# A change to a kernel

A Trainium2 kernel in raw Bass. Each change is traced through the code before it is run; then its result is given, and at the end why.

## The inputs

From the reference program:

~~~python
D_MODEL = 1024
BATCH = 1
SEQ = 512
DEPTH = 1
CHUNK = 64
MIX_WIDTH = D_MODEL
LRU_WIDTH = MIX_WIDTH // 2
ATT_WIDTH = MIX_WIDTH - LRU_WIDTH
LRU_BLOCKS = 8
LRU_BLOCK_W = LRU_WIDTH // LRU_BLOCKS
CONV_W = 4
LRU_C = 8.0
ATT_HEADS = 8
ATT_HEAD_DIM = ATT_WIDTH // ATT_HEADS
Q_BLOCK = 128
D_FF = -(-8 * D_MODEL // (3 * 256)) * 256
IN_COLS = 2 * LRU_WIDTH + 3 * ATT_WIDTH
EPS = 1e-6
GRID_W = 64
HEAD_DIM = 64
NA_HEADS = 8
NA_KH_MAX = 8
NA_KW = 16
NA_QBLK = 16
NA_BAND = 2 * NA_KW
NA_W = NA_HEADS * HEAD_DIM
GQA_HEADS = 8
GQA_KV_HEADS = 2
GQA_QBLK = 128
ROPE_THETA = 10000.0
GQA_Q_W = GQA_HEADS * HEAD_DIM
GQA_KV_W = GQA_KV_HEADS * HEAD_DIM
MEM_TOKENS = 256
MEM_HEADS = 4
MEM_HEAD_DIM = 128
MEM_W = MEM_HEADS * MEM_HEAD_DIM
N_BRANCH = 3
BRANCH_WIDTH = 512
GATE_W = N_BRANCH * D_MODEL
IN_W = 3 * NA_W + GQA_Q_W + 2 * GQA_KV_W + MEM_W + GATE_W
N_EXPERTS = 16
EC_CAPACITY_FACTOR = 2
D_FF_EXPERT = 1024
LN_EPS = 1e-5
RMS_EPS = 1e-6
NEG_INF = -1e30
def setup_inputs(seed=0):
    out = dict(first_inputs(seed))
    for name, value in second_inputs(seed + 1).items():
        if name != "x":
            out[name + "_2"] = value
    return out
def setup_inputs(seed=0):
    import zlib
    import numpy as np
    out = dict(_drawn_inputs(seed))
    spreads = {}
    factors = {'b_rg': 8.0,
     'b_ig': 8.0,
     'b_gate_2': 8.0,
     'na_rpb_2': 28.167,
     'gqa_q_gain_2': 8.0,
     'gqa_k_gain_2': 8.0,
     'ln2_b_2': 2.751}
    for name, (base, spread) in spreads.items():
        noise = np.random.default_rng([zlib.crc32(name.encode()), seed]).standard_normal(out[name].shape)
        drawn = base * np.exp(spread * noise) if base else spread * noise
        out[name] = __import__('jax').numpy.asarray(drawn.astype(out[name].dtype))
    for name, factor in factors.items():
        out[name] = (out[name] * factor).astype(out[name].dtype)
    return out
~~~

## The kernel

This version passes the check below. Parts that the changes do not touch are left out, as marked.

~~~python
from contextlib import ExitStack
import numpy as np
import concourse.bass as bass
from concourse import mybir
P = 128
S = 512
D = 1024
KT = D // P
TT = S // P
UC = 256
DFF = 2816
E = 16
CAP = 64
DFE = 1024
M = 256
# ... lines 16 to 22 stand in the diff
F32R = mybir.dt.float32r
U32 = mybir.dt.uint32
ALU = mybir.AluOpType
ACT = mybir.ActivationFunctionType
AX = mybir.AxisListType.X
C_ID, C_LT, C_NEG, C_NAM, C_ONE, C_TC = 0, 128, 256, 384, 480, 608
# ... lines 29 to 33 left out
class Step:
    def __init__(self, kind, counts, after=None, kw=None, dst=None, src=None,
                 u=None, w=None, c0=0, K=KT, mode=None, evac=None, nt=S, row0=0, who=(), r0=0,
                 dh=None, dl=None, nf=0, T=TT, k0=0, cols=UC, scale=None, perm=False, f32=False, const=1.0, n0=0,
                 d=0, grow=None, rows=None,
                 att=None, h=0, half=0, n=0, hs=(), qt=(), nkt=(), a=None):
        self.kind, self.counts, self.after, self.kw, self.dst, self.src = kind, counts, after, kw, dst, src
        self.u, self.w, self.c0, self.K, self.mode, self.evac = u, w, c0, K, mode, evac
        self.nt, self.row0, self.who, self.r0 = nt, row0, who, r0
        self.dh, self.dl, self.nf, self.T, self.scale = dh, dl, nf, T, scale
        self.perm, self.f32, self.const, self.n0 = perm, f32, const, n0
        self.d, self.grow, self.rows = d, grow, rows
        self.k0, self.cols = k0, cols
# ... lines 47 to 50 left out
    at = {}
    for st in plan:
        st.at = dict(at)
# ... lines 54 to 57 left out
def build(nc, x, w_in, w_out, w_ffn_in, w_ffn_out, mem, w_in2, w_memkv, w_branch, w_out2, w_router,
# ... lines 59 to 61 left out
    def at(name, kb, shape, dt=F32):
        return nc.alloc_sbuf_tensor_at(name, shape, dt, offset=base + int(kb * 1024), align_bytes=32)
    def sem(name):
        return ctx.enter_context(nc.semaphore(name))
# ... lines 66 to 92 left out
    GQT = at("GQT", 88, [P, TT, 512])
    R0 = 96.5
    LR = at("LR", R0 + 40, [P, 4, S])
    MEMT = at("MEMT", R0 + 40, [P, 2, D])
# ... lines 97 to 103 stand in the diff
    YAH = at("YAH", R0 + 40, [P, 4, S], F32R)
    FG = at("FG", R0 + 16, [P, 2, S])
    FP = at("FP", R0 + 20, [P, 2, S])
    VB = at("VB", R0 + 32, [P, 4, 2, 512])
    QG = at("QG", R0 + 16, [P, 4, S])
    KG = at("KG", R0 + 24, [P, 2, S])
# ... lines 110 to 122 stand in the diff
    ST = at("ST", 181, [P, 128])
    MKT = at("MKT", 181.5, [P, 4, M])
    MV = at("MV", 185.5, [P, 2, 512])
    PB = at("PB", 189.5, [P, 2, 2, S])
# ... lines 127 to 133 left out
    SLOT = at("SLOT", 0.5625, [P, TT, E])
    CHO = at("CHO", 1, [P, 2, TT, E], F32R)
    CSUM = at("CSUM", 1.5, [P, 2, TT, E])
# ... lines 137 to 141 left out
    XS = [at(f"XS{i}", kb, [P, KT, QE, CAP]) for i, kb in enumerate((8, 48))]
# ... lines 143 to 145 left out
    YHM = at("YHM", 40, [P, D], F32R)
    YLM = at("YLM", 44, [P, D], F32R)
    YH7 = at("YH7", 8, [P, D], F32R)
    YL7 = at("YL7", 12, [P, D], F32R)
    JUNK = at("JUNK", 48, [P, 4, 512])
    IOTA = at("IOTA", 205.5, [P, S])
    GCOL = at("GCOL", 180.8125, [P, E // 2])
    ICOL = at("ICOL", 180.875, [P, E // 2])
    IDR = at("IDR", 180, [P, P], F32R)
    LN2R = at("LN2R", 0, [P, 2, D])
# ... lines 156 to 160 left out
    LGT = at("LGT", 15.5, [P, TT, E])
    X2H = at("X2H", 64, [P, TT, D], F32R)
    X2L = at("X2L", 80, [P, TT, D], F32R)
    ps = [ctx.enter_context(nc.psum_tensor(f"bank{i}", [P, 512], F32)) for i in range(8)]
# ... lines 165 to 171 stand in the diff
    def vec(c, n=1):
        return VEC[:, c:c + n]
# ... lines 174 to 180 stand in the diff
    consts_in, vec_in, mem_in, rows_in, b48_in, xre_in, out_in, bd_in, bd0, moe_in = (
        sem(n) for n in "consts_in vec_in mem_in rows_in b48_in xre_in out_in bd_in bd0 moe_in".split())
    xd = nc.dram_tensor("x_saved", (S, D), F32, kind="Internal").ap().rearrange("(t p) d -> p t d", p=P)
    win_rpb = nc.dram_tensor("win_rpb", (16, 120, 48), F32, kind="Internal").ap()
    win_in = sem("win_in")
    rows2_in = sem("rows2_in")
    wr_in = sem("wr_in")
    lnc_in = sem("lnc_in")
    late_in = sem("late_in")
    def wait(e, name, values, less=0):
        v = values.get(name, 0) - less
        if v > 0:
            e.wait_ge(s[name], v)
# ... lines 194 to 197 left out
    def add(kind, counts, **kw):
        st = Step(kind, counts, **kw)
        plan.append(st)
        return st
    def unit(w, c0, K, mode, evac, dst=None, src="x", nt=S, row0=0, k0=0, split=0, **kw):
# ... lines 203 to 244 left out
    def tx(src, dh, dl, nf, T, scale=None, perm=False, f32=False, const=1.0, **kw):
# ... lines 246 to 299 left out
    rms(X, XN, D, ready=x_in)
    tx(XN, XH, XL, KT, TT, scale=V_GMIX, feeds="x", by_token=True)
# ... lines 302 to 355 left out
    rms(X, XN, D, after=plan[-1])
    memv(0)()
    tx(XN, XH, XL, KT, TT, scale=V_GFFN, feeds="x")
# ... lines 359 to 415 left out
    tx(GQT, QG, None, 4, TT, f32=True, const=0.125, loose=True)
# ... lines 417 to 424 left out
    fill = {0: small[0:2], **{i: [f] for i, f in enumerate(small[2:], 1)}}
    ml = attention("mem", 4, 2, fill, lambda i: gl)
    def msplit(f0, n):
        add("msplit", dict(ms_hi=n, ms_lo=n), n0=f0, n=n)
# ... lines 429 to 440 left out
    for k0 in (0, 4):
        for j in range(2):
            unit(w_out2[0], 512 * j, 4, "wide", "accX" if k0 else "mixX", k0=k0, row0=P * k0,
# ... lines 444 to 450 stand in the diff
    for st, r in results:
        a += st.who[r] == "act"
        d += st.who[r] == "dve"
# ... lines 454 to 470 left out
    class Chain:
        def __init__(self, e, name):
            self.e, self.s, self.n = e, sem(name), 0
        def link(self, ins):
            ins.then_inc(self.s, 1)
            self.n += 1
            self.e.wait_ge(self.s, self.n)
# ... lines 478 to 539 left out
    def rotate(engine, link, t, two, i, factors, op):
        xn = rope_views()[0]
        for n, col in enumerate(factors):
            f = CST[:, col + 32 * t:col + 32 * t + 32].unsqueeze(1).to_broadcast([P, 10, 32])
# ... lines 544 to 548 left out
        return engine.tensor_tensor(kk[:, :, i::2], two[:, 0, 8:10], two[:, 1, 8:10], op)
    def tokens_first(st, f, bank, dst):
        t, g = divmod(f, 2)
        return bank.rearrange("p (f c) -> p f c", c=P), dst[:, 4 * g:4 * g + 4, t * P:t * P + P]
# ... lines 553 to 559 stand in the diff
    YB = [SB] * (E // 2 - 1) + [[LIN[2], PV]]
    FB = [LIN[0:2], [LIN[2], PV], TR, SB]
    gu_v = w_gu[0].rearrange("e (k p) f -> p (e k) f", p=P)
    dn_v = w_down[0].rearrange("e (i p k) d -> p (e i) (k d)", k=2, p=P)
    todo = [("G", 0)]
    for g in range(1, E // 2):
        todo += [("G", g), ("D", g - 1)]
    todo.append(("D", E // 2 - 1))
    order = [(kind, g, c) for kind, g in todo for c in range(16 if kind == "G" else 8)]
    chunks = len(order)
    ringed = [n for n in range(chunks) if n not in ONCE]
    place_of = {n: r for r, n in enumerate(ringed)}
    def ring_place(n):
        return place_of.get(n)
    def weight(n, f):
        r = ring_place(n)
        return ONCE[n][f // 1024][:, f % 1024:f % 1024 + 512] if r is None else RING[r % RS][:, f:f + 512]
    LAST = E // 2 - 1
    FIN = (0, 2, 3, 1)
    last_in = [sem(f"last_in{h}") for h in range(2)]
    row_half, fsc, fct = sem("row_half"), sem("fsc"), sem("fct")
    def scattered_last(t, h):
        return 7 + h if t == FIN[-1] else 3 * h + FIN.index(t) + 1
    def experts_sp(sp):
        def load(n):
            (kind, g, c), r = order[n], ring_place(n)
            if kind == "G":
                src = gu_v[:, 8 * (2 * g + c % 2) + c // 2, :]
            else:
                src = dn_v[:, (2 * g + c % 2) * 4 + c // 2, :]
            if r is not None:
                sp.dma_start(RING[r % RS][:, :], src).then_inc(ring_in[r % RS], 16)
                return
            for h in range(2):
                if n == AFTER_LOGITS and h:
                    sp.wait_ge(s["lg2"], 1)
                sp.dma_start(ONCE[n][h][:, :], src[:, 1024 * h:1024 * h + 1024]).then_inc(once_in[n], 16)
        wait(sp, "pv", total)
        for r in (2, 3, 4, 8, 9, 10):
            load(ringed[r])
        wait(sp, "ms_hi", total)
        wait(sp, "ms_lo", total)
        for r in (5, 6, 7):
            load(ringed[r])
        wait(sp, "w_lo", total)
# ... lines 605 to 611 stand in the diff
        for n in ringed[RS:-2]:
            slot_free(n)
            load(n)
        for h in range(2):
            for n in (chunks - 2, chunks - 1):
                if h == 0:
                    slot_free(n)
                src = dn_v[:, (2 * LAST + n % 2) * 4 + 3, :].rearrange("p (k d) -> p k d", k=2)
                slot = RING[ring_place(n) % RS][:, :].rearrange("p (k d) -> p k d", k=2)
                c = slice(512 * h, 512 * h + 512)
                sp.dma_start(slot[:, :, c], src[:, :, c]).then_inc(last_in[h], 16)
        for done, n, t in ((s["fnr"], 1, 0), (s["fnr"], 2, 3), (s["fnrm"], 2, 1), (s["fnr"], 3, 2)):
            sp.wait_ge(done, n)
            sp.dma_start(out[0].rearrange("(t p) d -> t p d", p=P)[t], X[:, t, :]).then_inc(out_in, 16)
# ... lines 626 to 632 stand in the diff
                                    ALU.subtract).then_inc(s["x2l"], 1)
        pool.wait_ge(spread, 4)
        for i, t in enumerate((0, 3, 2)):
            pool.wait_ge(s["ftn"], i + 1)
            nc.gpsimd.tensor_tensor(X[:, t, :], X[:, t, :], LN2R[:, 1, :], ALU.add).then_inc(s["fnr"], 1)
    def experts_act(act, chain):
        A = nc.scalar.activation
        act.preload_act_table_set("exp_and_others")
        wait(act, "pv", total)
        act.dma_start(IOTA[:, :], consts[:, C_IOTA:C_IOTA + S]).then_inc(moe_in, 16)
        act.wait_ge(lnc_in, 32)
        for k in range(0, KT, 2):
            act.wait_ge(s["xt_ps"], k + 1)
            A(X2T[:, k, :], TX8[k][:, :], ACT.Identity, scale=LNC[:, 0, k:k + 1],
              bias=LNC[:, 1, k:k + 1]).then_inc(s["xtA"], 1)
        act.wait_ge(s["lgp"], 1)
        A(LGP[:, :], PV[:, :], ACT.Copy).then_inc(s["lgc"], 1)
        act.wait_ge(s["lgs"], 1)
        A(LGT[:, :, :], LGT[:, :, :], ACT.Exp).then_inc(s["afp"], 1)
        for t in range(EARLY, TT):
            if t < TT - 1:
                act.wait_ge(s["t1A"], t + 1)
            else:
                act.wait_ge(s["t1D"], 1)
            A(X2H[:, t, :], X[:, t, :], ACT.Copy).then_inc(s["x2h"], 1)
        act.wait_ge(s["af"], 1)
        A(RTOK[:, :, 1:1 + E], LGT[:, :, :], ACT.Copy).then_inc(s["rtok"], 1)
        for c in (0, 33):
            A(RTOK[:, :, c:c + 1], CST[:, C_TC:C_TC + TT].unsqueeze(2), ACT.Copy).then_inc(s["rtok"], 1)
        A(LTR[:, :], CST[:, C_LT:C_LT + P], ACT.Identity, scale=-1.0,
          bias=CST[:, C_ONE:C_ONE + 1]).then_inc(s["rtok"], 1)
        A(ONR[:, :], ones, ACT.Copy).then_inc(s["rtok"], 1)
        def outputs(g):
            act.wait_ge(s["colg"], g // 2 + 1)
            if g and g < LAST:
                act.wait_ge(sct, 8 * g)
            dst = YH7 if g == LAST else YHM
            for h in range(2):
# ... lines 671 to 676 stand in the diff
        def tokens(p, batches):
            for d in (2 * j + i for j in batches for i in range(2)):
                act.wait_ge(gth, 4 * p + d // 2 + 1)
                bank = SB[d // 2 % 2][:, d % 2 * 256:d % 2 * 256 + 256]
                A(XS[p % 2][:, d, :, :], bank.rearrange("p (e c) -> p e c", e=QE), ACT.Identity,
                  scale=LNC[:, 0, d:d + 1], bias=LNC[:, 1, d:d + 1]).then_inc(xsc, 1)
        def gated(g):
            act.wait_ge(used, 16 * g + 16 + 8 * max(g - 1, 0))
            if g:
                act.wait_ge(tp, 2 * g)
# ... lines 687 to 694 stand in the diff
                  ACT.Copy).then_inc(hc, 1)
        tokens(0, range(4))
        for kind, g in todo:
            if kind == "D":
                if g == LAST:
                    act.preload_act_table_set("sqrt_and_others")
                else:
                    act.wait_ge(used, 16 * g + 32 + 8 * g + 8)
                outputs(g)
# ... lines 704 to 709 stand in the diff
                    act.wait_ge(acc, 8 * (LAST - 2) + 2 * t + 2)
                    A(X2H[:, t, :], X[:, t, :], ACT.Copy).then_inc(s["x2h"], 1)
                for q in range(4):
# ... lines 713 to 715 left out
        def root(t):
            act.wait_ge(s["fms"], (0, 3, 1).index(t) + 1)
            A(ST[:, 4 + t:5 + t], ST[:, 97 + 2 * t:98 + 2 * t], ACT.Sqrt,
              bias=CST[:, C_EPS5:C_EPS5 + 1]).then_inc(s["fsd"], 1)
        def scaled(t, turn):
            act.wait_ge(fct, turn)
            A(X[:, t, :], X[:, t, :], ACT.Copy, scale=ST[:, 8 + t:9 + t]).then_inc(s["ftn"], 1)
        mean, part, square = ST[:, 100:101], ST[:, 72:74], ST[:, 74:77]
        for h in range(2):
            act.wait_ge(fsc, scattered_last(2, h))
            ins = A(JUNK[:, h, :], FB[2][h][:, :], ACT.Identity, scale=1.0 / D, accum_out=part[:, h:h + 1])
# ... lines 727 to 733 left out
        A(ST[:, 6:7], square[:, 2:3], ACT.Sqrt, scale=1.0 / D, bias=CST[:, C_EPS5:C_EPS5 + 1]).then_inc(s["fsd"], 1)
# ... lines 735 to 739 left out
    def experts_dve(dve, chain):
        V, link = nc.vector, chain.link
        for k in range(1, KT, 2):
            dve.wait_ge(s["xt_ps"], k + 1)
            V.tensor_scalar(X2T[:, k, :], TX8[k][:, :], LNC[:, 0, k:k + 1], LNC[:, 1, k:k + 1], ALU.mult,
                            ALU.add).then_inc(s["xtD"], 1)
        dve.wait_ge(s["lg2"], 1)
        lg = LIN[0][:, 0:TT * E].rearrange("p (t e) -> p t e", e=E)
        link(V.tensor_reduce(ST[:, 0:4], lg, AX, ALU.max))
        V.tensor_tensor(LGT[:, :, :], lg, ST[:, 0:4].unsqueeze(2).to_broadcast([P, TT, E]),
                        ALU.subtract).then_inc(s["lgs"], 1)
        dve.wait_ge(s["afp"], 1)
        link(V.tensor_reduce(ST[:, 4:8], LGT[:, :, :], AX, ALU.add))
        link(V.reciprocal(ST[:, 8:12], ST[:, 4:8]))
        V.tensor_tensor(LGT[:, :, :], LGT[:, :, :], ST[:, 8:12].unsqueeze(2).to_broadcast([P, TT, E]),
                        ALU.mult).then_inc(s["af"], 1)
        dve.wait_ge(s["ixp"], 1)
# ... lines 757 to 765 left out
        V.tensor_reduce(THR[:, :], VMX[:, :], AX, ALU.min).then_inc(s["top"], 1)
        dve.wait_ge(s["rtok"], 1)
        V.tensor_tensor(RTOK[:, :, 1 + E:1 + 2 * E], LGT[:, :, :], RTOK[:, :, 1:1 + E].bitcast(F32),
                        ALU.subtract).then_inc(s["rtok"], 1)
        dve.wait_ge(s["ixp"], 2)
        least = LIN[1][:, 0:E].unsqueeze(1).to_broadcast([P, TT, E])
        V.tensor_tensor(CHO[:, 0], LGT[:, :, :], least, ALU.is_gt)
        V.tensor_tensor(CHO[:, 1], LGT[:, :, :], least, ALU.is_equal).then_inc(s["top"], 1)
        dve.wait_ge(s["ixp"], 3)
# ... lines 775 to 778 left out
        def one_hot_tokens(p):
            for u in range(0, TT, 2):
                V.tensor_tensor(OHT[:, u:u + 2, :].rearrange("p t (e c) -> p t e c", c=CAP),
                                SLOT[:, u:u + 2, QE * p:QE * p + QE].unsqueeze(3).to_broadcast([P, 2, QE, CAP]),
                                IOTA[:, 1:1 + CAP].unsqueeze(1).unsqueeze(1).to_broadcast([P, 2, QE, CAP]),
                                ALU.is_equal).then_inc(oht, 1)
        def slot_columns(p):
            dve.wait_ge(s["cols"], p + 1)
            link(V.tensor_copy(GX[:, :, :], TR[1][:, 0:68].rearrange("p (j c) -> p j c", j=2)))
            V.tensor_copy(ICOL[:, 2 * p:2 * p + 2], GX[:, :, 0])
            for e in range(2):
# ... lines 790 to 792 left out
                ins = V.tensor_tensor(GCOL[half, 2 * p:2 * p + 2], gx[:, c:c + 37:36], gx[:, c + E:c + E + 37:36],
                                      ALU.add)
            ins.then_inc(s["colg"], 1)
            dve.wait_ge(s["colg"], p + 1)
        one_hot_tokens(0)
        slot_columns(0)
        def outputs(g):
            hi, lo = (YH7, YL7) if g == LAST else (YHM, YLM)
            for h in range(2):
                dve.wait_ge(yh, 2 * g + h + 1)
                c = slice(512 * h, 512 * h + 512)
                V.scalar_tensor_tensor(lo[:, c], YB[g][h][:, :], GCOL[:, g:g + 1],
                                       hi[:, c].bitcast(F32), ALU.mult, ALU.subtract).then_inc(yl, 1)
# ... lines 806 to 820 stand in the diff
                gated(x)
                if x % 2 and x < LAST:
                    slot_columns(x // 2 + 1)
                if x % 2 == 0 and x < LAST - 1:
# ... lines 825 to 830 stand in the diff
                        accumulate(x, k)
            if idx + 1 < len(todo) and todo[idx + 1][0] == "D":
                slots_of(todo[idx + 1][1])
        def moments(t):
# ... lines 835 to 838 left out
            V.bn_aggr(ST[:, 96 + 2 * t:98 + 2 * t],
                      ST[:, 48 + 12 * t:60 + 12 * t].rearrange("p (i c) -> p i c", i=2)).then_inc(s["fms"], 1)
            dve.wait_ge(s["fms"], (0, 3, 1).index(t) + 1)
        def centred(t, turn):
            for h in range(2):
                c = slice(512 * h, 512 * h + 512)
                dst = FB[t][h][:, :] if t == FIN[-1] else X[:, t, c]
# ... lines 846 to 848 left out
            dve.wait_ge(s["fsd"], turn)
            return V.reciprocal(ST[:, 8 + t:9 + t], ST[:, 4 + t:5 + t])
        dve.wait_ge(spread, 4)
# ... lines 852 to 858 left out
        for h in range(2):
            c = slice(512 * h, 512 * h + 512)
            V.scalar_tensor_tensor(X[:, 1, c], FB[1][h][:, :], ST[:, 9:10], LN2R[:, 1, c],
                                   ALU.mult, ALU.add).then_inc(s["fnrm"], 1)
    def experts_pe(pe):
        T = nc.tensor
        for name in ("o", "p", "ptA", "ptD", "tx_hi", "tx_lo"):
            wait(pe, name, total)
        def transposed(k, t):
            return T.transpose(TX8[k][:, t * P:t * P + P], X[:, t, k * P:k * P + P], ident)
        def features_made(k):
            pe.wait_ge(s["xtD" if k % 2 else "xtA"], k // 2 + 1)
        for t in range(TT - 1):
            pe.wait_ge(s["t1A"], t + 1)
            for k in range(4):
                transposed(k, t)
        for name in ("evA", "evD"):
            wait(pe, name, total)
# ... lines 877 to 879 left out
        pe.wait_ge(s["t1D"], 1)
        for k in range(KT - 1):
            transposed(k, TT - 1).then_inc(s["xt_ps"], 1)
# ... lines 883 to 885 left out
        ins.then_inc(s["xt_ps"], 1)
        pe.wait_ge(s["wrp"], 1)
# ... lines 888 to 891 left out
        ins.then_inc(s["lgp"], 1)
        pe.wait_ge(s["lgc"], 1)
        for t in range(TT):
            ins = T.matmul(LIN[0][:, E * t:E * t + E], LGP[:, t * P:t * P + P], SEL[:, :], start=True, stop=True)
        ins.then_inc(s["lg2"], 1)
        pe.wait_ge(s["af"], 1)
# ... lines 898 to 900 left out
        ins.then_inc(s["ixp"], 1)
        pe.wait_ge(s["x2h"], 1)
        for _ in range(29):
            T.matmul(LIN[0][:, :], X2H[:, 0, 0:P], X2H[:, 0, 0:S], start=True, stop=True)
        pe.wait_ge(s["top"], 1)
        T.transpose(LIN[1][:, 0:E], THR[0:E, :].to_broadcast([E, P]), ident[0:E, 0:E]).then_inc(s["ixp"], 1)
        pe.wait_ge(s["rtok"], 6)
        pe.wait_ge(s["top"], 2)
# ... lines 909 to 917 left out
        ins.then_inc(s["ixp"], 1)
        for _ in range(5):
            T.matmul(LIN[0][:, :], X2H[:, 0, 0:P], X2H[:, 0, 0:S], start=True, stop=True)
        pe.wait_ge(s["x2l"], TT)
        def gather(p, batch):
            if batch == 0:
                pe.wait_ge(oht, 2 * p + 1)
# ... lines 925 to 928 left out
            for d in (2 * batch, 2 * batch + 1):
                o = SB[batch % 2][:, d % 2 * 256:d % 2 * 256 + 256]
                for t in range(TT):
                    if d == 0 and t == 2:
                        pe.wait_ge(oht, 2 * p + 2)
                    T.matmul(o, X2H[:, t, d * P:d * P + P], OHT[:, t, :], start=t == 0, stop=False)
                    ins = T.matmul(o, X2L[:, t, d * P:d * P + P], OHT[:, t, :], start=False, stop=t == TT - 1)
            ins.then_inc(gth, 1)
        def columns(p, scattered):
            if scattered:
                pe.wait_ge(acc, scattered)
# ... lines 940 to 943 left out
            ins.then_inc(s["cols"], 1)
        def scatter(g, k):
# ... lines 946 to 950 left out
            if k == 1:
                pe.wait_ge(s["colg"], min(g // 2 + 2, QUADS))
            if k >= 2:
                pe.wait_ge(acc, 8 * g + k - 1)
            T.matmul(TR[k % 2][:, :], SS[:, g % 2, t], YHM[:, c], start=True, stop=False)
            T.matmul(TR[k % 2][:, :], SS[:, g % 2, t], YLM[:, c], start=False, stop=True).then_inc(sct, 1)
        def residual(t):
            pe.wait_ge(s["x2h"], TT + FIN.index(t) + 1)
            pe.wait_ge(s["x2l"], TT + FIN.index(t) + 1)
            for h in range(2):
                c = slice(512 * h, 512 * h + 512)
                T.matmul(FB[t][h][:, :], IDR[:, :], X2H[:, t, c], start=True, stop=False)
                T.matmul(FB[t][h][:, :], IDR[:, :], X2L[:, t, c], start=False, stop=False)
        def late_scatter(g, t, halves=(0, 1)):
            hi, lo = (YH7, YL7) if g == LAST else (YHM, YLM)
            for h in halves:
                c = slice(512 * h, 512 * h + 512)
                T.matmul(FB[t][h][:, :], SS[:, g % 2, t * P:t * P + P], hi[:, c], start=False, stop=False)
                ins = T.matmul(FB[t][h][:, :], SS[:, g % 2, t * P:t * P + P], lo[:, c], start=False, stop=g == LAST)
                if g == LAST:
                    ins.then_inc(fsc, 1)
        def hidden(g, scattered):
            pe.wait_ge(hm, 2 * g + 2)
            if scattered:
                pe.wait_ge(acc, scattered)
            for f in range(KT):
                c = slice(f // 2 * 2 * P + f % 2, f // 2 * 2 * P + 2 * P, 2)
# ... lines 978 to 994 stand in the diff
                pe.wait_ge(once_in[n], 32)
            elif n < chunks - 2:
                pe.wait_ge(ring_in[r % RS], 16 * (r // RS + 1))
# ... lines 998 to 1011 left out
        def down(g, c, n):
            r = c // 2
            if r == 0:
                pe.wait_ge(hc, 2 * g + 2)
                if g == LAST:
                    pe.wait_ge(hm, E)
# ... lines 1018 to 1035 left out
        scattered = 0
        for n, (kind, x, c) in enumerate(order):
            if c == 0:
                prev = order[n - 1][:2] if n else None
            if kind == "G" and x % 2 and x < LAST and c in (6, 8, 10, 12):
                gather(x // 2 + 1, c // 2 - 3)
            if (kind, x) == ("G", 0) and c in (4, 8):
# ... lines 1043 to 1045 left out
            landed(n)
            if c % 2:
                if kind == "G":
                    gate_up(x, c, n)
                else:
                    down(x, c, n)
                if prev and prev[0] == "G" and c == 3:
                    hidden(prev[1], 8 * scattered)
# ... lines 1054 to 1061 stand in the diff
                    for k in ((0, 1, 2), (3, 4, 5), (6, 7))[c // 2]:
                        scatter(prev[1], k)
                    scattered = prev[1] + 1
                if (kind, x) == ("D", LAST - 1):
                    if c == 1:
                        pe.wait_ge(su, E)
                        residual(0)
                    if c == 5:
                        pe.wait_ge(hc, E)
                        pe.wait_ge(spread, 4)
                        residual(2)
                if (kind, x) == ("D", LAST):
                    if c == 1:
                        pe.wait_ge(ssr, LAST)
                        pe.wait_ge(yh, 2 * LAST)
                        pe.wait_ge(yl, 2 * LAST)
                        late_scatter(LAST - 1, 0)
                    if c == 3:
                        residual(3)
                        late_scatter(LAST - 1, 2)
                    if c == 5:
                        late_scatter(LAST - 1, 3)
        pe.wait_ge(ssr, E // 2)
        for h in range(2):
            pe.wait_ge(yh, E - 1 + h)
            pe.wait_ge(yl, E - 1 + h)
# ... lines 1088 to 1095 left out
    def _(sp):
        for t in range(TT):
            sp.dma_start(X[:, t, :], xv[t]).then_inc(x_in[t], 16)
        for st in plan:
            if st.kind == "unit":
                u, K = st.u, st.K
                if u >= 2:
                    sp.wait_ge(s["w_lo"], u - 1)
                if u == 1:
                    sp.wait_ge(raw_in[0], 32)
                dst = RAW[:, u % 2, :K * st.cols].rearrange("p (k c) -> p k c", c=st.cols)
                if st.evac == "ffn":
                    for g in range(2):
                        src = st.w[:, g * DFF + st.c0:g * DFF + st.c0 + P].rearrange("(k p) c -> p k c", p=P)
                        sp.dma_start(dst[:, :, g * P:g * P + P], src).then_inc(raw_in[u % 2], 16)
                else:
                    src = st.w[st.row0:st.row0 + K * P, st.c0:st.c0 + st.cols].rearrange("(k p) c -> p k c", p=P)
                    for h in range(2):
                        kk = slice(h * K // 2, (h + 1) * K // 2)
                        sp.dma_start(dst[:, kk, :], src[:, kk, :]).then_inc(raw_in[u % 2], 16)
                if u == 1:
                    sp.dma_start(MEMT[:, :, :], mem[0].rearrange("(t p) d -> p t d", p=P)).then_inc(mem_in, 16)
                    for a, b in ((C_LT, C_ONE), (C_COS, C_N1)):
                        sp.dma_start(CST[:, a:b], consts[:, a:b]).then_inc(late_in, 16)
# ... lines 1120 to 1122 left out
    def _(pool):
        pool_chain = Chain(pool, "pool_chain")
# ... lines 1125 to 1134 left out
        for i in range(2):
            with nc.allow_non_contiguous_dma(reason="a column per partition"):
                pool.dma_start(LNC[:, i, :], rows[1 + i].rearrange("(k p) -> p k", p=P)).then_inc(lnc_in, 16)
# ... lines 1138 to 1140 left out
        for st in plan:
            if st.kind == "gains":
                wait(pool, "qk", st.at)
                pool.dma_start(GFIN[:, :], rows[0].partition_broadcast(P)).then_inc(rows_in, 16)
            elif st.kind == "save":
                wait(pool, "nrm", st.at)
                pool.dma_start(xd, X[:, :, :]).then_inc(s["saved"], 16)
            elif st.kind == "reload":
                wait(pool, "res", st.at)
                pool.dma_start(X[:, :, :], xd).then_inc(xre_in, 16)
            elif st.kind == "band":
                wait(pool, "evA", st.at)
                wait(pool, "evD", st.at)
                cols = slice(256 * st.half, 256 * st.half + 256)
                bs = (0, 8, 24, 32)[st.h]
                for b in range(2):
                    for a in range(2):
                        pool.dma_start(VB[(2 * b + a) * 32:(2 * b + a) * 32 + 32, st.h, :, cols],
                                       VN[a * 64 + bs:a * 64 + bs + 32, b::2, cols]).then_inc(s[f"band{st.half}"], 16)
            elif st.kind == "rope":
                t = st.half
                pool.wait_ge(s["rxn"], t + 1)
                rotate(nc.gpsimd, pool_chain.link, t, rope_views()[2], 1, (C_SIN, C_COS),
# ... lines 1164 to 1171 stand in the diff
                    if t == EARLY:
                        pool.wait_ge(s["af"], 1)
# ... lines 1174 to 1187 stand in the diff
                wait(pool, "tx_lo", st.end)
                pool.wait_ge(win_in, 16 * 16)
                for r in range(8):
                    src = bass.AP(win_rpb.tensor, (7 - r) * 48, [[120 * 48, 16], [15 * 48, 8], [1, 8 * 48]])
                    pool.dma_start(B48[r::8, :, :, :].rearrange("p h r j -> p h (r j)"), src).then_inc(b48_in, 16)
            elif st.kind == "N":
                a, c = st.a, 24 + 2 * (st.a.n % 2)
                pool.wait_ge(s["rcp"], st.end["rcp"])
# ... lines 1196 to 1198 left out
                ins.then_inc(s["pn"], 1)
    @block.scalar
    def _(act):
        chain = Chain(act, "act_chain")
        link = chain.link
        A = nc.scalar.activation
        for a, b in ((C_ID, C_LT), (C_ONE, C_COS)):
            act.dma_start(CST[:, a:b], consts[:, a:b]).then_inc(consts_in, 16)
# ... lines 1207 to 1210 left out
        def split_hi(u):
# ... lines 1212 to 1218 left out
            if u == 0:
                A(WH[:, 0, :n // 2], RAW[:, 0, :n // 2], ACT.Copy).then_inc(s["w0_hi"], 1)
                return
            A(WH[:, u % 2, :n], RAW[:, u % 2, :n], ACT.Copy).then_inc(s["w_hi"], 1)
        def evacuate(st, now):
            if st.evac == "gate" and st.kw["g"] == 1 and st.kw["j"] < 2:
                act.wait_ge(s["band1"], 16 * 4 * 4)
# ... lines 1226 to 1229 left out
            for r in now.now:
                n, who = st.r0 + r, st.who[r]
                bank = LIN[lin_of[n]]
                if st.evac == "ffn" and r == 1:
                    act.wait_ge(s["evD"], res_shares[n][1])
                    f = st.kw["f"]
                    A(AH[:, f, :], FP[:, f % 2, :], ACT.Copy).then_inc(s["act_hi"], 1)
# ... lines 1237 to 1264 left out
        def exponentials(a):
            n = a.n
            if n >= 2:
                act.wait_ge(s["tr"], n - 1)
                wait(act, "rcp", a.at, 1)
# ... lines 1270 to 1276 left out
        for st in plan:
# ... lines 1278 to 1283 left out
            elif k == "tx":
                for f in range(st.nf):
# ... lines 1286 to 1291 left out
                    scale = st.const if st.scale is None else vec(st.scale + f)
                    A(dst, src, ACT.Copy, scale=scale).then_inc(s["tx_hi"], 1)
                    if "by_token" in st.kw and f == KT // 2 - 1:
                        half = slice(KT // 2 * UC, KT * UC)
                        A(WH[:, 0, half], RAW[:, 0, half], ACT.Copy).then_inc(s["w_hi"], 1)
            elif k == "rms" and "ready" in st.kw:
                for t in range(TT):
# ... lines 1299 to 1302 left out
                    A(ST[:, 4 + t:5 + t], ST[:, t:t + 1], ACT.Sqrt, scale=1.0 / st.d, bias=eps6).then_inc(s["sd"], 1)
                split_hi(0)
                act.wait_ge(vec_in, 16)
            elif k == "rms":
                if st is fin:
                    act.preload_act_table_set("sqrt_and_others")
                for t in range(TT):
# ... lines 1310 to 1313 left out
                    A(ST[:, 4 + t:5 + t], ST[:, t:t + 1], ACT.Sqrt, scale=1.0 / st.d, bias=eps6).then_inc(s["sd"], 1)
            elif k == "ln":
                for t in range(TT):
                    act.wait_ge(s["ms"], st.at.get("ms", 0) + t + 1)
                    A(ST[:, 4 + t:5 + t], ST[:, 97 + 2 * t:98 + 2 * t], ACT.Sqrt,
                      bias=CST[:, C_EPS5:C_EPS5 + 1]).then_inc(s["sd"], 1)
                    if t < TT - 1:
                        act.wait_ge(s["rc"], st.at.get("rc", 0) + t + 1)
                        A(X[:, t, :], X[:, t, :], ACT.Identity, scale=ST[:, 8 + t:9 + t],
                          bias=ST[:, 12 + t:13 + t]).then_inc(s["t1A"], 1)
                    if t < EARLY:
                        act.wait_ge(s["t1A"], t + 1)
                        A(X2H[:, t, :], X[:, t, :], ACT.Copy).then_inc(s["x2h"], 1)
# ... lines 1327 to 1358 left out
            elif k == "lnorm":
                act.wait_ge(s["res"], st.r0 + 1)
                A(ST[:, 32:36], LIN[lin_of[st.r0]][:, 0:TT], ACT.Sqrt, scale=1.0 / 512, bias=eps6).then_inc(s["evA"], 1)
                act.preload_act_table_set("sigmoid_and_others")
            elif k == "lsplit":
                wait(act, "res", st.after.end)
                for c in range(4):
                    A(XH[:, c, :], YL_[:, c, :], ACT.Copy, scale=vec(V_GLRU + c)).then_inc(s["yhi"], 1)
# ... lines 1367 to 1382 left out
            elif k == "asum":
                act.wait_ge(s["asq"], 1)
                A(ST[:, 36:40], ST[:, 124:128], ACT.Sqrt, scale=1.0 / 512, bias=eps6).then_inc(s["arc"], 1)
            elif k == "O" and st.a.att == "stick":
                src, hi, _ = features(st.a)
                act.wait_ge(s["pv"], st.a.n + 1)
                A(SQ[:, :], src, ACT.Square).then_inc(s["sq"], 1)
                A(hi, src, ACT.Copy, scale=vec(V_GATT + st.a.h)).then_inc(s["ohi"], 1)
            elif k == "O":
# ... lines 1392 to 1395 left out
                A(hi, src, ACT.Copy).then_inc(s["ohi"], 1)
            elif k == "msplit":
                wait(act, "evD", st.at)
                wait(act, "res", st.at)
                for f in range(st.n0, st.n0 + st.n):
                    A(XH[:, f, :], MG[:, f, :], ACT.Copy, scale=0.5).then_inc(s["ms_hi"], 1)
        experts_act(act, chain)
    @block.vector
    def _(dve):
        chain = Chain(dve, "dve_chain")
        link = chain.link
        V = nc.vector
# ... lines 1408 to 1421 left out
        def evacuate(st, now):
            for r in now.now:
# ... lines 1424 to 1428 left out
                if st.evac in ("accX", "mixX"):
                    xs = X[:, r, st.c0:st.c0 + st.cols]
# ... lines 1431 to 1438 left out
                elif st.evac == "accX":
                    dve.wait_ge(s["evD"], st.at["evD"])
                    if "part" in st.kw:
                        dve.wait_ge(s["rat" if st.kw["part"] else "lrs"], 1)
# ... lines 1443 to 1624 left out
                V.tensor_copy(WR[:, :, 0:E], wr_rows).then_inc(s["wrp"], 1)
# ... lines 1626 to 1705 left out
    def _(pe):
        T = nc.tensor
# ... lines 1708 to 1725 left out
            by_tiles = fresh is txx and st.mode == "T"
# ... lines 1727 to 1815 left out
        for st in plan:
# ... lines 1817 to 1900 left out
            elif k == "O":
# ... lines 1902 to 1907 left out
                for kt in range(a.nkt[0]):
                    first, last = kt == 0, kt == a.nkt[0] - 1
# ... lines 1910 to 1937 left out
    for at, f in ((C_COS, np.cos), (C_SIN, np.sin)):
# ... lines 1939 to 1941 left out
def kernel(**inputs):
# ... lines 1943 to 1945 left out
    def cols(v):
# ... lines 1947 to 1952 left out
    rows = np.concatenate([a["norm_final"][None], a["ln1_g_2"], a["ln1_b_2"], a["ln2_g_2"], a["ln2_b_2"]])
# ... lines 1954 to 1965 left out
~~~

## The check

Each version is built for the chip and then run in the instruction-level simulator with its race detector on. The run must end, and the outputs must be finite and agree with the reference within bounds. A version can fail by a data race, a semaphore race, a deadlock, NaN or inf, wrong values, a read of memory that it has not written, or a refusal by the build. The simulator fills memory that was never written with NaN and refuses most reads of bytes that still belong to an earlier tile. The race detector takes semaphore waits and drains, with what follows from them, as order. Queue order serves between TensorE's matmuls and transposes, except in the row-tile case below; on another engine it does not order a compute instruction's write after an earlier compute instruction's read, whatever the distance. It also counts as data races, when nothing orders them, two engines on one PSUM bank and 32-partition quadrant, reads included; two matmuls from different row tiles of one tiling mode into one bank and quadrant; and two Pool instructions in which different Q7 cores both read or both write the same 16 partitions, the cores being counted from each operand's start partition. A wait on an engine's compute instruction covers its earlier compute instructions. Most reads of SBUF or PSUM bytes last written under another tensor's name are refused, padding included.

## Change 1, to the kernel above

~~~diff
--- before.py
+++ after.py
@@ -16,7 +16,8 @@
 QE = 4
 RS = 13
 EARLY = 2
-AFTER_LOGITS = 22
+AFTER_LOGITS = 28
+IN_X = (21, 35)
 ALPHA = 2.0 ** 0.25
 NEG = -1e30
 F32 = mybir.dt.float32
@@ -97,7 +98,7 @@
     RAW = at("RAW", R0, [P, 2, KT * UC])
     RING = [at(f"RING{i}", kb, [P, 2048]) for i, kb in enumerate((*(R0 + 8 * i for i in range(8)), 181.5, 189.5, 197.5, 56, 16))]
     ONCE = {n: [at(f"ONCE{n}{h}", kb, [P, 1024]) for h, kb in enumerate(kbs)]
-            for n, kbs in ((7, (36, 40)), (14, (48, 52)), (AFTER_LOGITS, (44, 32)))}
+            for n, kbs in ((7, (36, 28)), (14, (48, 52)), (AFTER_LOGITS, (24, 32)), (38, (40, 44)))}
     QT = at("QT", R0 + 16, [P, 4, S])
     KTT = at("KTT", R0 + 24, [P, 4, S])
     VT = at("VT", R0 + 32, [P, TT, 512])
@@ -110,13 +111,15 @@
     QM = at("QM", R0 + 32, [P, 4, S])
     RT = at("RT", R0 + 48, [P, 3, 640])
     GFIN = at("GFIN", R0 + 24, [P, D])
-    LNR = at("LNR", 24, [P, 2, D])
+    LN1R = at("LN1R", 8, [P, 2, D])
+    RES = at("RES", 64, [P, TT, D])
     LGP = at("LGP", 32, [P, S])
     SEL = at("SEL", 34, [P, E])
     LNC = at("LNC", 180.9375, [P, 2, KT])
     GT = [at(f"GT{i}", kb, [P, 2, 2, S]) for i, kb in enumerate((72, 88, R0 + 40))]
     MG = at("MG", R0 + 48, [P, KT, S])
     X = at("X", 160.5, [P, TT, D])
+    ONCE.update({n: [X[:, 2 * i + h, :] for h in range(2)] for i, n in enumerate(IN_X)})
     B48 = at("B48", 160.5, [P, 8, 8, 48])
     CST = at("CST", 176.5, [P, C_N1])
     VEC = at("VEC", 180, [P, V_N])
@@ -165,7 +168,7 @@
     LIN, SB, TR, PV = ps[0:3], ps[3:5], ps[5:7], ps[7]
     TXB = [TR[0], TR[1], SB[0], SB[1]]
     ident = CST[:, C_ID:C_ID + P]
-    ROW2 = CST[0:8, C_LT:C_LT + 256]
+    ROWS = CST[0:16, C_LT:C_LT + 256]
     wr_rows = CST[:, C_NEG:C_NEG + KT * E].rearrange("p (k e) -> p k e", e=E)
     TX8 = [TR[0], TR[1], SB[0], SB[1], LIN[1], LIN[2], LIN[0], TR[0]]
     ones = CST[:, C_ONE:C_ONE + P]
@@ -174,7 +177,7 @@
     raw_in = [sem(f"raw_in{i}") for i in range(2)]
     names = """w_hi w_lo res evA evD act_hi act_lo tx_ps tx_hi tx_lo ms sd rc nrm conv gmm sig ysm w0_hi w0_lo
                lexp lgl lt lm2 lsq lin lrec ysq yn yhi ylo qk mx e_ab msk p tr ptA ptD pv o rope rxn rope_p
-               ms_hi ms_lo saved band0 band1 x2h x2l xal lgp lgs afp af top ixp rtok cols colg rcp pn ohi t1A t1D wrp xt_ps xtA xtD lgc lg2 sq ass rat lrs asq arc fms fsd fnr ftn fnrm""".split()
+               ms_hi ms_lo saved band0 band1 x2h x2l lgp lgs afp af top ixp rtok cols colg rcp pn ohi t1A t1D wrp xt_ps xtA xtD lgc lg2 sq ass rat lrs asq arc fms fsd fnr ftn fnrm""".split()
     names.extend(["rms_q", "rsd_q"])
     s = {n: sem(n) for n in names}
     x_in = [sem(f"x_in{t}") for t in range(TT)]
@@ -444,7 +447,7 @@
                  later=KT - k0 - 4)
     last_mix = plan[-1]
     ln1 = add("ln", dict(ms=TT, sd=TT, rc=TT - 1, t1A=TT - 1, t1D=1), after=plan[-1])
-    router = add("router", dict(xt_ps=KT, xtA=KT // 2, xtD=KT // 2, lgp=1, xal=TT))
+    router = add("router", dict(xt_ps=KT, xtA=KT // 2, xtD=KT // 2, lgp=1))
     total = number(plan)
     res_shares = []
     a = d = 0
@@ -553,7 +556,7 @@
     QUADS = E // QE
     ring_in = [sem(f"ring_in{i}") for i in range(RS)]
     once_in = {n: sem(f"once_in{n}") for n in ONCE}
-    row_ps, spread = sem("row_ps"), sem("spread")
+    row1_ps, spread1, row_ps, spread, resid = (sem(n) for n in "row1_ps spread1 row_ps spread resid".split())
     (used, oht, ssr, gth, xsc, su, hm, tp, hc, yh, yl, sct, acc) = (
         sem(n) for n in "used oht ssr gth xsc su hm tp hc yh yl sct acc".split())
     GU = [LIN[0], LIN[1], LIN[2], PV]
@@ -605,7 +608,11 @@
         for r in (0, 1):
             load(ringed[r])
         wait(sp, "res", total)
-        for n in (*ringed[RS - 2:RS], *sorted(ONCE)):
+        for n in (*ringed[RS - 2:RS], 7, 14, 38, AFTER_LOGITS):
+            load(n)
+        sp.wait_ge(s["x2l"], TT)
+        sp.wait_ge(s["xt_ps"], KT)
+        for n in IN_X:
             load(n)
         def slot_free(n):
             sp.wait_ge(used, ringed[ring_place(n) - RS] + 1)
@@ -626,7 +633,16 @@
         sp.wait_ge(out_in, 16 * TT)
     def experts_pool(pool, link):
         pool.wait_ge(gth, 4)
-        pool.dma_start(ROW2[:, :], rows[3:5].rearrange("i (k c) -> (i k) c", c=256)).then_inc(rows2_in, 16)
+        pool.dma_start(ROWS[:, :], rows[1:5].rearrange("i (k c) -> (i k) c", c=256)).then_inc(rows2_in, 16)
+        pool.wait_ge(gth, 4 * QUADS)
+        for t in range(TT):
+            link(nc.gpsimd.tensor_tensor(RES[:, t, :], RES[:, t, :], X2L[:, t, :].bitcast(F32), ALU.add))
+        pool.wait_ge(spread1, 2)
+        for t in range(TT):
+            link(nc.gpsimd.tensor_tensor(RES[:, t, :], RES[:, t, :], LN1R[:, 0, :], ALU.mult))
+        pool.wait_ge(spread1, 4)
+        for t in range(TT):
+            nc.gpsimd.tensor_tensor(RES[:, t, :], RES[:, t, :], LN1R[:, 1, :], ALU.add).then_inc(resid, 1)
         for i, t in enumerate(FIN):
             pool.wait_ge(s["x2h"], TT + i + 1)
             nc.gpsimd.tensor_tensor(X2L[:, t, :], X[:, t, :], X2H[:, t, :].bitcast(F32),
@@ -671,6 +687,10 @@
                 if g == LAST:
                     act.wait_ge(row_half, h + 1)
                 A(dst[:, 512 * h:512 * h + 512], YB[g][h][:, :], ACT.Copy, scale=GCOL[:, g:g + 1]).then_inc(yh, 1)
+        def residual_rows(q):
+            act.wait_ge(row1_ps, q + 1)
+            A(LN1R[:, q // 2, 512 * (q % 2):512 * (q % 2) + 512], TR[1][:, :], ACT.Copy,
+              scale=ALPHA).then_inc(spread1, 1)
         def rows_spread(q):
             act.wait_ge(row_ps, q + 1)
             A(LN2R[:, q // 2, 512 * (q % 2):512 * (q % 2) + 512], TR[1][:, :], ACT.Copy).then_inc(spread, 1)
@@ -687,8 +707,6 @@
             for h in range(2):
                 A(SG[:, 512 * h:512 * h + 512], GU[h][:, :], ACT.Silu).then_inc(su, 1)
         def hidden(g):
-            if g == 0:
-                wait(act, "xal", total)
             for i in range(2):
                 act.wait_ge(tp, 2 * g + i + 1)
                 A(HT[:, g % 2, 4 * i:4 * i + 4, :], TR[i][:, :].rearrange("p (f s) -> p f s", s=P),
@@ -704,6 +722,9 @@
                 continue
             if g % 2 and g < LAST:
                 tokens(g // 2 + 1, range(4))
+            if g == LAST - 1:
+                for q in range(4):
+                    residual_rows(q)
             if g == LAST:
                 A(IDR[:, :], ident, ACT.Copy)
                 for t in FIN:
@@ -806,15 +827,16 @@
         def accumulate(g, k):
             dve.wait_ge(sct, 8 * g + k + 1)
             xs = X[:, k // 2, 512 * (k % 2):512 * (k % 2) + 512]
-            V.tensor_tensor(xs, TR[k % 2][:, :], xs, ALU.add).then_inc(acc, 1)
+            if g == 0:
+                V.tensor_copy(xs, TR[k % 2][:, :]).then_inc(acc, 1)
+            else:
+                V.tensor_tensor(xs, TR[k % 2][:, :], xs, ALU.add).then_inc(acc, 1)
         def gated(g):
             for h in range(2):
                 dve.wait_ge(su, 2 * g + h + 1)
                 sg = SG[:, 512 * h:512 * h + 512]
                 V.tensor_tensor(sg, GU[2 + h][:, :], sg, ALU.mult).then_inc(hm, 1)
         def slots_of(g):
-            if g == 0:
-                wait(dve, "xal", total)
             V.tensor_scalar(SS[:, g % 2, :], IOTA[:, :], ICOL[:, g:g + 1], None, ALU.is_equal).then_inc(ssr, 1)
         for idx, (kind, x) in enumerate(todo):
             if kind == "G":
@@ -825,6 +847,10 @@
                     dve.wait_ge(gth, 2 * x + 4)
                     one_hot_tokens(x // 2 + 1)
             else:
+                if x == LAST - 2:
+                    for t in range(TT):
+                        dve.wait_ge(resid, t + 1)
+                        link(V.tensor_tensor(X[:, t, :], X[:, t, :], RES[:, t, :], ALU.add))
                 outputs(x)
                 if x < LAST - 1:
                     for k in range(2 * TT):
@@ -978,17 +1004,17 @@
                 ins = T.transpose(TR[f // 4][:, f % 4 * P:f % 4 * P + P], SG[:, c], ident)
                 if f % 4 == 3:
                     ins.then_inc(tp, 1)
-        def spread_rows(q):
+        def spread_rows(q, first, done, landed):
             if q:
-                pe.wait_ge(spread, q)
+                pe.wait_ge(done, q)
             else:
                 pe.wait_ge(rows2_in, 16)
-                pe.wait_ge(acc, 8 * (E // 2 - 2))
+                pe.wait_ge(acc, 8 * scattered)
             for h in range(2):
-                ins = T.matmul(TR[1][:, 256 * h:256 * h + 256],
-                               ident[0:8, 2 * q + h:2 * q + h + 1].to_broadcast([8, P]), ROW2[:, :],
+                r = first + 2 * q + h
+                ins = T.matmul(TR[1][:, 256 * h:256 * h + 256], ident[0:16, r:r + 1].to_broadcast([16, P]), ROWS[:, :],
                                start=True, stop=True)
-            ins.then_inc(row_ps, 1)
+            ins.then_inc(landed, 1)
         def landed(n):
             r = ring_place(n)
             if r is None:
@@ -1054,8 +1080,10 @@
                 if kind == "D" and x % 2 == 0 and x < LAST - 1 and c == 7:
                     pe.wait_ge(hc, 2 * x + 4)
                     columns(x // 2 + 1, 8 * scattered)
+                if (kind, x) == ("G", LAST - 1) and c > 8:
+                    spread_rows(c // 2 - 4, 0, spread1, row1_ps)
                 if (kind, x) == ("G", LAST) and c > 8:
-                    spread_rows(c // 2 - 4)
+                    spread_rows(c // 2 - 4, 8, spread, row_ps)
                 if prev and prev[0] == "D" and prev[1] < LAST - 1 and c < 7:
                     if c == 1:
                         pe.wait_ge(hc, 2 * prev[1] + 4)
@@ -1164,8 +1192,6 @@
                        ALU.add).then_inc(s["rope_p"], 1)
             elif st is ln1:
                 wait(pool, "res", st.at)
-                for i in range(2):
-                    pool.dma_start(LNR[:, i, :], rows[1 + i].partition_broadcast(P)).then_inc(rows_in, 16)
             elif st is router:
                 pool.wait_ge(s["wrp"], 1)
                 for t in range(TT):
@@ -1174,14 +1200,6 @@
                     pool.wait_ge(s["x2h"], t + 1)
                     nc.gpsimd.tensor_tensor(X2L[:, t, :], X[:, t, :], X2H[:, t, :].bitcast(F32),
                                             ALU.subtract).then_inc(s["x2l"], 1)
-                pool.wait_ge(rows_in, 48)
-                pool.wait_ge(oht, 2)
-                pool_chain.link(nc.gpsimd.tensor_scalar(LNR[:, :, :], LNR[:, :, :], ALPHA, 1.0, ALU.mult, ALU.mult))
-                pool.wait_ge(s["xt_ps"], KT)
-                pool.wait_ge(s["x2l"], TT)
-                for t in range(TT):
-                    pool_chain.link(nc.gpsimd.tensor_tensor(X[:, t, :], X[:, t, :], LNR[:, 0, :], ALU.mult))
-                    nc.gpsimd.tensor_tensor(X[:, t, :], X[:, t, :], LNR[:, 1, :], ALU.add).then_inc(s["xal"], 1)
                 experts_pool(pool, pool_chain.link)
             elif st is txx:
                 wait(pool, "saved", st.at)
~~~

### Trace

1. Hunks in order.
- Constants: AFTER_LOGITS goes 22 to 28; IN_X = (21, 35) is new.
- ONCE places: chunk 7 at 36/28, 14 at 48/52, 28 at 24/32, 38 at 40/44.
- LNR at 24 is replaced by LN1R at 8 ([P,2,D], 8 KiB) and RES at 64 ([P,TT,D], 16 KiB). ONCE gains slices of X for chunks 21 and 35.
- ROW2 (8 partitions) becomes ROWS (16). Semaphore `xal` goes, also from the router's counts; `row1_ps`, `spread1`, `resid` come.
- SP: load order, and new waits on x2l and xt_ps.
- Pool: loads four rows; builds RES in three passes.
- ACT: `residual_rows` into LN1R; loses the xal wait. DVE: g == 0 copies into X; loses the xal wait; adds RES at D5.
- PE: `spread_rows` is generalised and also called in G6. Pool loses the LNR loads and the in-place scaling of X.

2. Chunk numbering. `order` is G0 0-15, G1 16-31, D0 32-39, G2 40-55, D1 56-63. So 21 is G1 c=5, 28 is G1 c=12, 35 is D0 c=3, 38 is D0 c=6. `once_in` is built from ONCE after the update, so all six have semaphores, each with two DMAs of 16, and `landed` waits 32. `weight` indexes `ONCE[n][f // 1024][:, ...]`; an X slice is [P,1024], so f = 0..1536 stays inside it.

3. Does the DMA into X overtake a reader of the normalised X? SP does `sp.wait_ge(s["x2l"], TT)` and `sp.wait_ge(s["xt_ps"], KT)`. Each x2l increment follows `pool.wait_ge(s["x2h"], t + 1)`, so the ACT copies and Pool reads of all four tiles are over; xt_ps = 8 covers the PE transposes. The bytes are written and read under the name X. That order holds.

4. Does DVE overwrite X while PE still reads chunks 21 or 35? `accumulate(0, k)` waits `sct` 8*0+k+1; PE issues scatter(0, k) in G2, after every D0 matmul, and matmuls complete in program order. For k=0 it does `V.tensor_copy(xs, TR[k % 2][:, :])`, so weights left in X are replaced and not summed. k=0..7 cover all four tiles in two halves each; later g adds. The wait on sct is the order needed.

5. Chunk 38 lies on YHM (40) and YLM (44). ACT's outputs(0) comes after `act.wait_ge(used, 16 * g + 32 + 8 * g + 8)` = 40, the count through D0, and DVE's YLM write follows yh. The weights are dead by then. Chunk 28 h=1 at 32 lies on LGP and SEL; SP waits lg2 = 1 first, and lg2 follows the matmuls that read them. Places 24 and 28 were LNR's, whose loads are gone. The other tenants of 24-48 (SG, HT and so on) are declared in left-out lines, so nothing is concluded on them.

6. SP deadlock question: the loads for 21 and 35 wait x2l = 4, which needs x2h, af and wrp. PE itself waits `x2l` TT before gather, so none of these needs an expert weight. No cycle.

7. ROWS. The DMA waits gth = 4. PE reached gather after rtok = 6, which covers the LTR read of C_LT; wr_rows was copied before wrp. rows[1:5] is four rows of 1024, giving 16 rows of 256. r = first+2q+h: first=0, q=0 gives 0,1 (ln1 gain, first half); q=3 gives 6,7 (bias, second half); first=8 gives the ln2 rows, the last being 15. The one-hot operand is [16,P] against ROWS of 16 partitions, both from partition 0. Legal.

8. TR[1] in G6. c = 9, 11, 13, 15 give q = 0..3. At q=0 PE waits acc 8*5 = 40, so the scatter(4) results are drained; q = 1..3 wait spread1 = q. In G7 `scattered` is 6, giving 48, the former constant. After q=3 PE next writes TR[1] in hidden(6), after hm 14. hm comes from DVE after su, and su from ACT's Silu. `residual_rows` is printed ahead of the `g == LAST` branch; the gated call is in left-out lines 713 to 715, and if it follows, hm covers the fourth copy.

9. LN1R at 8..16 covers XS0. XS0 holds quads 0 and 2, the latter read in G4 and G5; the writes follow row1_ps, posted by PE in G6 after those matmuls. YH7 and YL7 overwrite LN1R only in D7; DVE's resid waits at D5 precede the acc counts that ACT awaits. Ordered. The two halves of LN1R are written under its name before Pool's spread1 >= 2 and >= 4 waits.

10. RES. Who writes it before its first read? Pool, after `pool.wait_ge(gth, 4 * QUADS)`, issues `nc.gpsimd.tensor_tensor(RES[:, t, :], RES[:, t, :], X2L[:, t, :].bitcast(F32), ALU.add)`. RES is at("RES", 64), 64..80 KiB, exactly X2H's bytes, but a separate allocation with its own name. The intended addend is X2H, written by ACT as `A(X2H[:, t, :], X[:, t, :], ACT.Copy)`. No printed line writes RES earlier, and RES is introduced by this diff, whose only uses are Pool's three passes and DVE's add. So for t=0 the first operand reads bytes last written under X2H. The check refuses most reads of bytes last written under another tensor's name. Elsewhere the code reads X2H as float by `X2H[:, t, :].bitcast(F32)`, keeping the name; here the name changes.

11. Is it reached? gth = 16 comes from gather(3, 3) in G5 c=12, well before the outputs. It is program order on Pool with no alternative branch, so every schedule reaches it. As arithmetic the passes are right: (hi + lo)·ALPHA·gain + ALPHA·bias. Ordering is right too: gth 16 covers the last gather of X2H and X2L, and DVE waits resid = 1..4.

12. Remaining places. DVE's X += RES at D5 follows accumulate(4) in its own stream and is linked, so accumulate(5) comes after. rows_in now reaches 16 from the gains load alone; the printed wait for 48 is removed with its loads. `xal` has no printed user left. Removing the xal wait in slots_of and hidden loses protection of X only, which step 4 supplies.

13. Weighing. The new waits and counts close, apart from the left-out placement in step 8. The one fault found is certain: Pool's first RES read takes bytes owned by X2H. The forecast is a refused read of another tile's data in Pool's first RES add.

Verdict before the run: it reads memory that it has not written, or goes out of bounds (chance of passing: 7 in 100).

### Result

The version read memory that it had not written, or went out of bounds.

~~~text
RuntimeError: Attempt to read data for sbuf tensor RES_114 (id: 71) accessed memory that's potentially conflicting with
  - X2H_165 (line 64, 
~~~

## Trying a fix

Step 10 found this. The refused reader, RES_114, is Pool's RES at 64; the conflicting name, X2H_165, is the split ACT wrote there. Line 64, where the message is cut, belongs to that second name. A repair must read X2H under its own name.

~~~diff
--- before.py
+++ after.py
@@ -637,5 +637,5 @@
         pool.wait_ge(gth, 4 * QUADS)
         for t in range(TT):
-            link(nc.gpsimd.tensor_tensor(RES[:, t, :], RES[:, t, :], X2L[:, t, :].bitcast(F32), ALU.add))
+            link(nc.gpsimd.tensor_tensor(RES[:, t, :], X2H[:, t, :].bitcast(F32), X2L[:, t, :].bitcast(F32), ALU.add))
         pool.wait_ge(spread1, 2)
         for t in range(TT):
~~~

Each first add now reads X2H under its own name and writes RES over exactly those bytes, leaving later tiles as X2H. The linked passes then read RES. ACT rewrites X2H only after accumulate(5), behind DVE's RES reads. No count or space changes. What remains at risk is a fault the refusal hid: left-out tenants of 24 to 40 KiB, or the unprinted place of ACT's gated call. Chance of passing: 83 in 100.

The patched version passed the check.

The run confirms that reading X2H by name ends the refusal and that no second fault shows in this check; the patched version was not run on a chip. The addresses, values, waits and order are as before, so only the check is satisfied. Nothing of the change is given up, and no printed line shows another place to mend. The forecast named the left-out tenants and gated call as risks only.

## Why change 1 failed

The rule that decides the case is the check's own: most reads of bytes last written under another tensor's name are refused, even at the same address and width. Before the change the residual was scaled in place as X, and Pool read the high part as `X2H[:, t, :].bitcast(F32)`, so reader and writer shared a name.

By the code a chip would not be harmed by this line: gth = 16 covers PE's reads before Pool overwrites the bytes.

The trace in hindsight. The forecast was right, by the right cause; steps 10 and 11 decide it and hold. Step 12's statement that dropping the xal waits loses protection of X only is unsupported: ACT's wait stood before its write of HT and DVE's before its write of SS, and neither tile's place is printed. Step 4 ties the copy into X to k=0; the code ties it to `g == 0`, for all eight k. Step 8's closing for the fourth `residual_rows` copy rested on the left-out gated call, and steps 5 and 12 left other tenants and the `rows_in` total to unseen lines. The refused add waits for gth = 16, which comes in G5, after the matmuls on chunks 28 and 38 and before step 8's place in G6. The patched version, which differs only in the operand, ran to the end and settles these places for the check. No second fault showed.

To carry over. When a change lays a new named tensor over live bytes to update them in place, check that every read of those bytes uses the name under which they were last written, even where address, dtype width and order all agree.
